# A change to a kernel

A Trainium2 kernel in Tile. Each change is traced through the code before it is run; then its result is given, and at the end why.

## The inputs

From the reference program:

~~~python
D_MODEL = 1024
BATCH = 1
SEQ = 512
DEPTH = 1
CONV_CH = D_MODEL
CONV_WIDTH = 31
N_HEADS = 16
HEAD_DIM = 64
ATTN_DIM = N_HEADS * HEAD_DIM
DILATION_GROUPS = ((128, 1), (512, 4), (2048, 16))
ATTN_BLOCK = 128
D_FF = 2816
FFN_CONV_WIDTH = 3
EPS = 1e-6
SPLITS = (2 * CONV_CH, 2 * CONV_CH + ATTN_DIM, 2 * CONV_CH + 2 * ATTN_DIM, 2 * CONV_CH + 3 * ATTN_DIM)
IN_COLS = 2 * CONV_CH + 3 * ATTN_DIM + 2 * D_MODEL
DEPTH_2 = 2
CHUNK = 64
Q_BLOCK = 128
N_MIXERS = 3
HEAD_DIM_2 = D_MODEL // N_HEADS
INNER = N_HEADS * HEAD_DIM_2
IDX_HEADS = 8
IDX_DIM = 64
TOPK_MAX = 256
DIFF_HEADS = N_HEADS // 2
DIFF_DIM = HEAD_DIM_2
ROPE_THETA = 10000.0
LN_EPS = 1e-5
RMS_EPS = 1e-5
ALPHA = (2.0 * DEPTH_2) ** 0.25
BETA = (8.0 * DEPTH_2) ** -0.25
A_IN = 4 * INNER + IDX_HEADS * IDX_DIM + IDX_HEADS + IDX_DIM
B_IN = 4 * INNER
C_IN = 4 * INNER
_drawn_inputs = setup_inputs
def setup_inputs(seed=0):
    out = dict(first_inputs(seed))
    for name, value in second_inputs(seed + 1).items():
        if name != "x":
            out[name + "_2"] = value
    return out
def setup_inputs(seed=0):
    import zlib
    import numpy as np
    out = dict(_drawn_inputs(seed))
    spreads = {}
    factors = {'gate_b': 8.0, 'conv_b': 3.847, 'q_norm_g': 3.914, 'k_norm_g': 3.407, 'ffn_conv_b': 3.867}
    for name, (base, spread) in spreads.items():
        noise = np.random.default_rng([zlib.crc32(name.encode()), seed]).standard_normal(out[name].shape)
        drawn = base * np.exp(spread * noise) if base else spread * noise
        out[name] = __import__('jax').numpy.asarray(drawn.astype(out[name].dtype))
    for name, factor in factors.items():
        out[name] = (out[name] * factor).astype(out[name].dtype)
    return out
~~~

## The kernel

This version passes the check below. Parts that the changes do not touch are left out, as marked.

~~~python
import math
from contextlib import ExitStack, contextmanager
import numpy as np
import concourse.bass as bass
import concourse.tile as tile
from concourse import mybir
from concourse._compat import with_exitstack
F32 = mybir.dt.float32
F32R = mybir.dt.float32r
I32 = mybir.dt.int32
AF = mybir.ActivationFunctionType
OP = mybir.AluOpType
AX = mybir.AxisListType
PSUM = bass.MemoryType.PSUM
S = 512
D = 1024
ND = D // 128
NT = S // 128
# ... lines 19 to 21 left out
CW = 31
TOPK = 128
NEG = -1.0e30
OUTSIDE = -3.0e38
TAKEN = -2.0e38
ALPHA = float(np.float32((2.0 * 2) ** 0.25))
# ... lines 28 to 34 stand in the diff
    inv = (1.0 / (np.float32(10000.0) ** (np.arange(0, dim, 2, dtype=np.float32) / np.float32(dim)))).astype(np.float32)
    ang = np.arange(S, dtype=np.float32)[:, None] * inv[None, :]
    cos, sin = np.cos(ang).astype(np.float32), np.sin(ang).astype(np.float32)
    place = np.concatenate([np.arange(0, 16), np.arange(32, 48), np.arange(16, 32), np.arange(48, 64)])
# ... lines 39 to 43 left out
class Weights:
    def __init__(self, tc, pool, load_ahead, split_ahead):
        self.tc, self.nc, self.pool = tc, tc.nc, pool
        self.blocks, self.raw, self.parts = [], {}, {}
        self.load_ahead, self.split_ahead = load_ahead, split_ahead
        self.at = self.loaded = self.split = 0
    def add(self, w, row, nk, col, n=128, kind="plain"):
        self.blocks.append((w, row, nk, col, n, kind))
    def load_one(self):
        i = self.loaded
        w, row, nk, col, n, kind = self.blocks[i]
        t = self.pool.tile([128, 8 * 128], F32, name="wraw", bufs=self.load_ahead)
        v = t[:, :nk * n].rearrange("p (k c) -> p k c", k=nk)
        self.nc.sync.dma_start(v, w[row:row + nk * 128, col:col + n].rearrange("(k p) c -> p k c", p=128))
        self.raw[i] = v
        self.loaded += 1
    def split_one(self):
# ... lines 61 to 64 left out
        hi = self.pool.tile([128, 8 * 128], F32R, name="whi", bufs=self.split_ahead + 2)
# ... lines 66 to 70 left out
        elif kind == "rope":
            pieces = []
            for half in range(2):
                def dst(t):
                    return t[:, :nk * n].rearrange("p (k f t d) -> p f k t d", f=2, t=2, d=16)[:, half]
                src = r.rearrange("p k c -> p (k c)").rearrange("p (k t f d) -> p f k t d", t=2, f=2, d=16)[:, half]
                pieces.append((dst(hi), dst(lo), src))
        else:
            pieces = [(hv[:, :, 64:72], lv[:, :, 64:72], r[:, :, 0:8])]
            for half in range(2):
# ... lines 81 to 83 left out
                src = r[:, :, 8:72].rearrange("p k (t f d) -> p f k t d", t=2, f=2)[:, half]
# ... lines 85 to 109 left out
def model_kernel(ctx: ExitStack, tc: tile.TileContext, x, norm1_g, w_in, gate_b, conv_w, conv_b, conv_norm_g,
                 w_conv_out, q_norm_g, k_norm_g, w_attn_out, w_out, norm2_g, w_up, ffn_conv_w, ffn_conv_b,
                 w_down, w_in_a, w_out_a, w_in_b, w_out_b, ln_g, ln_b, rope_c, rope_s, out, dbg=None):
    nc = tc.nc
    x, out = x[0], out[0]
    w_in, w_conv_out, w_attn_out, w_out, w_up, w_down = (t[0] for t in (w_in, w_conv_out, w_attn_out, w_out, w_up, w_down))
    w_in_a, w_out_a, w_in_b, w_out_b = (t[0] for t in (w_in_a, w_out_a, w_in_b, w_out_b))
    const = ctx.enter_context(tc.tile_pool(name="const", bufs=1))
    wpool = ctx.enter_context(tc.tile_pool(name="wpool", bufs=1))
    keep = ctx.enter_context(tc.tile_pool(name="keep", bufs=1))
    psum = ctx.enter_context(tc.tile_pool(name="psum", bufs=1, space=PSUM))
    def ps(tag, bufs):
        return psum.tile([128, S], F32, name=tag, bufs=bufs)
    def ps_proj():
        return ps("pj", 2)
    def ps_s():
        return ps("s", 2)
    def ps_t():
        return ps("pt", 3)
    def ps_o():
        return ps("o", 1)
    def f32(t):
        return t.bitcast(F32)
    @contextmanager
    def later(n):
        at = tc.cur_priority
# ... lines 136 to 139 left out
    no_sync = mybir.DependencyInfo(mybir.DependencyClass.NoSync, mybir.DependencyReason.DATA)
    def act(o, i, func, **kw):
        ins = nc.scalar.activation(o, i, func, **kw).ins
        if ordered["load"] is not None:
            tc.add_manual_dep(ins, ordered["load"].name, no_sync)
        ordered["since"].append(ins)
    def act_tables(name):
        ordered["load"], since = None, ordered["since"]
        ordered["since"] = []
        if name is not None:
            ordered["load"] = nc.scalar.preload_act_table_set(name).ins
            for ins in since:
                tc.add_manual_dep(ordered["load"], ins.name, no_sync)
    LN_EXP = "natural_log_exp_and_others"
    def dump(name, tiles):
        if dbg and name in dbg:
            for c, t in enumerate(tiles):
                nc.sync.dma_start(dbg[name][128 * c:128 * c + 128, :], t)
    ctx.enter_context(tc.manual_schedule(engines={mybir.EngineType.PE}))
# ... lines 159 to 165 stand in the diff
    nc.vector.memset(eps5, LN_EPS)
    one_col = const.tile([128, 1], F32, name="one_col")
    nc.vector.memset(one_col, 1.0)
    ones_d = const.tile([128, 128], F32R, name="ones_d")
    ones_h = const.tile([128, 128], F32R, name="ones_h")
    zero128 = const.tile([128, 128], F32, name="zero128")
    nc.vector.memset(zero128, 0.0)
    nc.vector.tensor_scalar(ones_d, zero128, 1.0 / D, None, op0=OP.add)
    nc.vector.tensor_scalar(ones_h, zero128, 2.0 / D, None, op0=OP.add)
    ones_b = const.tile([128, 128], F32R, name="ones_b")
    nc.vector.tensor_scalar(ones_b, zero128, 0.0, None, op0=OP.add)
    for r in range(2):
        a = slice(64 * r, 64 * r + 64)
        nc.vector.tensor_scalar(ones_b[a, a], zero128[a, a], 1.0 / 64, None, op0=OP.add)
# ... lines 180 to 186 stand in the diff
    for c in range(ND):
        for j in range(3):
# ... lines 189 to 195 stand in the diff
        for i in range(f0 + (f0 > 0), min(f0 + n + 1, NF)):
            W.add(w_up, 0, 8, FF + 128 * i)
            W.add(w_up, 0, 8, 128 * i)
        for c in range(ND):
            W.add(w_down, 128 * f0, n, 128 * c)
    W.add(w_in_a, 0, 8, 4608, 72, "wiki")
    for j in range(4):
        W.add(w_in_a, 0, 8, 4096 + 128 * j, 128, "rope")
    def add_heads2(c):
        W.add(w_in_a, 0, 8, 128 * c, 128, "rope")
        W.add(w_in_a, 0, 8, 1024 + 128 * c, 128, "rope")
        W.add(w_in_a, 0, 8, 2048 + 128 * c)
    def add_gates(w, cs):
        for c in cs:
            W.add(w, 0, 8, 3072 + 128 * c)
    add_gates(w_in_a, range(ND))
    for c in range(ND):
# ... lines 213 to 223 stand in the diff
    def ps_any():
        if not banks["wide"]:
            return ps_proj()
        banks["at"] += 1
        return ps_proj() if banks["at"] % 4 < 2 else ps_s()
    class Product:
        def __init__(self, w, row, nk, col, acts, done, n=128, t0=0):
            self.a = (w, row, col)
            self.nk, self.acts, self.done, self.n, self.t0 = nk, acts, done, n, t0
            self.p = None
            self.left = nk
        def chunk(self, k):
            if self.p is None:
                self.hv, self.lv = W.next(*self.a)
                self.p = ps_any()
            first, last = self.left == self.nk, self.left == 1
            self.left -= 1
            o = self.p[:self.n, :S - self.t0]
            ah, al = self.acts[k]
            ah, al = ah[:, self.t0:], al[:, self.t0:]
            nc.tensor.matmul(o, self.hv[:, k, :], ah, start=first, stop=False)
            nc.tensor.matmul(o, self.hv[:, k, :], al, start=False, stop=False)
            nc.tensor.matmul(o, self.lv[:, k, :], ah, start=False, stop=last)
            if last:
                self.done(self.p)
    class Stream:
        def __init__(self):
            self.todo, self.due, self.count = [], [], 0
        def add(self, *a, **kw):
            p = Product(*a, **kw)
            self.todo += [(p, k) for k in range(p.nk)]
        def together(self, *prods):
            for k in range(prods[0].nk):
                self.todo += [(p, k) for p in prods]
        def skewed(self, *prods):
            for p in prods:
                self.todo += [(p, k) for k in range(p.nk - 1)]
            self.todo += [(p, p.nk - 1) for p in prods]
        def after(self, n, fn):
            self.due.append((self.count + n, fn))
        def pull(self, n):
            while n > 0 and self.todo:
                p, k = self.todo.pop(0)
                self.count += 1
                p.chunk(k)
                n -= 1
                self.run_due()
            self.count += n
            self.run_due()
# ... lines 273 to 277 left out
        def finish(self):
            self.pull(len(self.todo))
            self.run_due(every=True)
    pe = Stream()
    def act_pair(pool, tag, bufs):
        h = pool.tile([128, S], F32R, name=tag + "h", bufs=bufs)
        l = pool.tile([128, S], F32R, name=tag + "l", bufs=bufs)
        return h, l
    def sum_over_channels(pool, t, ones, p):
        h, l = act_pair(pool, "st", 2)
        nc.scalar.copy(h, t)
# ... lines 289 to 364 stand in the diff
    def values(o, v, r, parts, kts, first, last):
        for i, kt in enumerate(kts):
            h, l, at = parts[kt]
            n = S - 128 * kt
            for j, t in enumerate((h, l)):
                nc.tensor.matmul(o[:, 128 * kt:], v[:, kt, r], t[:, at:at + n], start=first and i == 0 and j == 0,
                                 stop=last and i == len(kts) - 1 and j == 1, skip_group_check=True)
# ... lines 372 to 376 left out
    def queries(pool, src, scale=1.0, bufs=2):
# ... lines 378 to 395 left out
    class HeadPair:
# ... lines 397 to 412 left out
        def turn(self, r, group):
            pt = ps_t()
            h, l = act_pair(self.pool, "PT", 3)
            at = 0
            for kt in group:
                self.parts[r, kt] = (h, l, at)
                for qt in range(kt, NT):
                    k0 = OFF[qt] + 128 * (qt - kt if self.backwards else kt)
                    nc.tensor.transpose(pt[:, at:at + 128], self.P[r][:, k0:k0 + 128], ident)
                    at += 128
            nc.scalar.copy(h[:, :at], pt[:, :at])
            nc.vector.tensor_sub(l[:, :at], pt[:, :at], f32(h)[:, :at])
        def weigh(self, r, group):
            first, last = group == GROUPS[0], group == GROUPS[-1]
# ... lines 427 to 436 left out
        def widen(self):
            pass
        def denominators(self):
            pass
    class SoftmaxPair(HeadPair):
        def __init__(self, tmps, pool, qk, v, bias, finish, scale=1.0):
# ... lines 443 to 451 left out
        def widen(self):
            rinv = self.pool.tile([128, 2, NT], F32, name="rinv", bufs=2)
            nc.vector.reciprocal(rinv, self.den)
            self.wide = tmp(self.tmps).rearrange("p (t r d) -> p t r d", t=NT, r=2)
            nc.vector.tensor_copy(self.wide, rinv.rearrange("p r t -> p t r")[:, :, :, None].to_broadcast([128, NT, 2, 64]))
# ... lines 457 to 462 left out
        def ended(self):
            self.finish(self.f, self.rb)
    class StickPair(HeadPair):
        backwards = True
        def __init__(self, tmps, pool, qk, v, finish):
            super().__init__(tmps, pool, qk, v)
            self.finish = finish
        def weights(self, r, qt, n, sc, pp):
            nc.vector.tensor_add(sc[:, :128], sc[:, :128], before)
            rest, left = (self.pool.tile([128, S], F32, name=t, bufs=2)[:, :n - 1] for t in ("rest", "left"))
            act(rest, sc[:, :n - 1], AF.Sigmoid, scale=-1.0)
            act(pp, sc, AF.Sigmoid)
            nc.vector.tensor_tensor_scan(left, rest, rest, 1.0, op0=OP.mult, op1=OP.bypass)
# ... lines 476 to 512 stand in the diff
            for t in range(NT):
                t0 = 128 * (NT - 1 - t if backwards else t)
                nc.tensor.transpose(pt[:, 128 * t:128 * t + 128], raw[:, t0:t0 + 128], ident)
            v = pool.tile([128, NT, 2, 128], F32R, name="v", bufs=2)
            vq = v.rearrange("p t r (j d) -> p t (r j) d", d=64)
            h, l = vq[:, :, 0::3, :], vq[:, :, 1:3, :]
            src = pt.rearrange("p (t r d) -> p t r d", t=NT, r=2)
            nc.scalar.copy(h, src)
            nc.vector.tensor_sub(l, src, f32(h))
            put(v)
# ... lines 523 to 529 stand in the diff
    hf = {}
    def up(i):
        us = {}
        def done(j):
            def fn(p):
# ... lines 535 to 544 left out
        def both():
            ug, uv = us[NF + i], us[i]
            th = fpool[0].tile([128, S], F32, name="th", bufs=2)
# ... lines 548 to 555 left out
    def down(part):
        f0, n = FF_PARTS[part]
        acts = [hf.pop(i) for i in range(f0, f0 + n)]
        def done(c):
            def fn(p):
# ... lines 561 to 569 left out
        for pr in up(i):
            pe.skewed(pr)
        pe.pull(len(pe.todo))
    with tc.tile_pool(name="mix1", bufs=1) as mix1:
        dist = mix1.tile([128, S], F32, name="dist")
        lnc = mix1.tile([128, S], F32, name="lnc")
        with tc.tile_pool(name="setup", bufs=1) as su:
# ... lines 577 to 583 left out
            for m in (3, 15):
                nc.vector.tensor_scalar(ti, dist_i, m, None, op0=OP.bitwise_and)
                nc.vector.tensor_scalar(t1, ti, 0.0, None, op0=OP.is_equal)
# ... lines 587 to 589 left out
            nc.vector.tensor_scalar(lnc, t1, 0.0, NEG, op0=OP.is_equal, op1=OP.mult)
            for m in (2, 3):
                nc.vector.tensor_scalar(t2, t1, float(m), math.log(m), op0=OP.is_equal, op1=OP.mult)
# ... lines 593 to 606 stand in the diff
        def gate_done(c, t):
            def done(p):
                act(t, p, AF.Tanh, bias=gate_half[:, c:c + 1], scale=0.5)
                tga[c] = t
            return done
        with tc.tile_pool(name="loop1", bufs=1) as lp:
            act_tables("exp_and_others")
            banks["wide"] = True
            def glu(c):
                t = tmp(lp)
# ... lines 617 to 634 stand in the diff
                    def norm(raw, h, l):
                        pn = ps_t()
                        nc.tensor.matmul(pn, ones_b, h, start=True, stop=False)
                        nc.tensor.matmul(pn, ones_b, l, start=False, stop=True)
                        r = tmp(lp)
                        act(r, pn, AF.Ln, bias=eps6)
                        act(r, r, AF.Exp, scale=-0.5)
                        nc.vector.scalar_tensor_tensor(raw, raw, g, r, op0=OP.mult, op1=OP.mult)
                        qk[j] = (queries, keys)[j](lp, raw)
                    def done(p):
                        raw = tmp(lp)
                        nc.scalar.copy(raw, p)
                        sq = tmp(lp)
                        nc.scalar.activation(sq, p, AF.Square)
                        h, l = act_pair(lp, "st", 1)
                        nc.vector.tensor_copy(h, sq)
                        nc.vector.tensor_sub(l, sq, f32(h))
                        pe.after(6, lambda: norm(raw, h, l))
                    return done
                pe.add(w_in, 0, 8, 2048 + 128 * c, hT, normed(0, qg8))
                pe.add(w_in, 0, 8, 3072 + 128 * c, hT, normed(1, kg))
# ... lines 656 to 662 stand in the diff
                for r in range(2):
                    b = lp.tile([128, S], F32, name="B", bufs=2)
                    slope = 2.0 ** (-8.0 * (2 * c + r + 1) / NH)
                    nc.vector.scalar_tensor_tensor(b, dist, -float(np.float32(slope)), lnc, op0=OP.mult, op1=OP.add)
                    B.append(b)
                qk = heads.pop(c)
                return SoftmaxPair(lp, lp, (qk[0], qk[1]), lambda: qk["v"], lambda r, qt: B[r][:, 384 - 128 * qt:], finish1(c))
            def stream1(c):
                if c + 2 < ND:
                    heads1(c + 2)
                elif c + 2 == ND:
                    act_tables(None)
                    for i in range(3):
                        t = mix1.tile([128, S], F32, name="tg0", bufs=3)
                        pe.add(w_in, 0, 8, 5120 + 128 * i, hT, gate_done(i, t))
            act_tables(LN_EXP)
# ... lines 679 to 694 stand in the diff
                    nc.scalar.activation(ssum, accs[c], AF.Square)
# ... lines 696 to 704 stand in the diff
            aS = []
            for c in range(ND):
                t = accs[c]
                nc.vector.scalar_tensor_tensor(t, t, cg_half[:, c:c + 1], rc, op0=OP.mult, op1=OP.mult)
# ... lines 709 to 743 stand in the diff
                xr = mp.tile([128, NT, 128], F32, name="xr", bufs=2)
                nc.sync.dma_start(xr, x[:, 128 * c:128 * c + 128].rearrange("(t p) c -> p t c", p=128))
                px = ps_t()
                for t in range(NT):
                    nc.tensor.transpose(px[:, 128 * t:128 * t + 128], xr[:, t, :], ident)
                xc = kept()
                nc.scalar.copy(xc, px)
                x1.append(xc)
            def x1_done(c):
                def done(p):
                    xc = x1[c]
                    nc.vector.tensor_add(xc, xc, p)
                    t = mp.tile([128, S], F32, name="th", bufs=3)
# ... lines 757 to 763 left out
                    else:
                        sq = mp.tile([128, S], F32, name="th", bufs=3)
# ... lines 766 to 772 left out
            prods = [Product(w_out, 0, 8, 128 * c, sS, x1_done(c)) for c in range(ND)]
# ... lines 774 to 778 left out
            pn = ps_t()
# ... lines 780 to 788 left out
    with tc.tile_pool(name="ffn", bufs=1) as fp:
        fpool.append(fp)
        pe.pull(8)
        for part, (f0, n) in enumerate(FF_PARTS):
            for i in range(f0 + 1, min(f0 + n + 1, NF)):
                run(i)
            prods = down(part)
# ... lines 796 to 800 left out
    def gates(w, col, acts, gs, cs):
        def done(c):
            def fn(p):
# ... lines 804 to 806 left out
                if c in waiting:
                    waiting.pop(c)()
# ... lines 809 to 822 left out
    gs, og, waiting = {}, [], {}
    outs = []
    class Outward:
        def __init__(self, w, og, xin, i, last):
            self.xin, self.i, self.last = xin, i, last
            self.es, self.ys = [], []
            self.prods = [Product(w, 0, 8, 128 * c, og, self.done(c)) for c in range(ND)]
            self.begun = 0
        def early(self):
# ... lines 832 to 837 stand in the diff
                h, l = self.xin[c]
                nc.vector.scalar_tensor_tensor(e, f32(h), ALPHA, p, op0=OP.mult, op1=OP.add)
                nc.vector.scalar_tensor_tensor(e, f32(l), ALPHA, e, op0=OP.mult, op1=OP.add)
                self.es.append(e)
# ... lines 842 to 861 left out
        def shift(self, c):
# ... lines 863 to 867 left out
            else:
                sq = self.pool.tile([128, S], F32, name="sq", bufs=3)
                nc.scalar.activation(sq, es[c], AF.Square)
# ... lines 871 to 873 left out
                    eng.tensor_add(s1, s1, es[c])
                eng.tensor_add(s2, s2, sq)
        def run(self, pool):
# ... lines 877 to 886 stand in the diff
            sum_over_channels(pool, self.s1, ones_d, p1)
            sum_over_channels(pool, self.s2, ones_d, p2)
            mu = self.part
            nc.scalar.copy(mu, p1)
            nc.scalar.activation(var, p1, AF.Square)
            nc.vector.tensor_sub(var, p2, var)
            act(var, var, AF.Ln, bias=eps5)
# ... lines 894 to 915 left out
    with tc.tile_pool(name="dsa", bufs=1) as dp:
# ... lines 917 to 931 left out
        heads = {}
# ... lines 933 to 941 left out
        gprods = gates(w_in_a, 3072, xS, gs, range(ND))
        banks["wide"] = False
        with tc.tile_pool(name="idx", bufs=1) as xp:
# ... lines 945 to 947 left out
            def wiki(p):
# ... lines 949 to 955 left out
                def turn():
                    pt = ps_t()
                    for t in range(NT):
                        nc.tensor.transpose(pt[:, 8 * t:8 * t + 8], wiT[:, 128 * t:128 * t + 128], ident[:8, :8])
                    nc.vector.tensor_scalar(wi.rearrange("p a b -> p (a b)"), pt[:, :8 * NT], 8.0 ** -0.5, None, op0=OP.mult)
# ... lines 961 to 969 left out
            score = xp.tile([128, 1280], F32, name="score")
# ... lines 971 to 1001 left out
        with tc.tile_pool(name="loop2", bufs=1) as lp:
            for g in gprods[3:]:
                pe.skewed(g)
# ... lines 1005 to 1011 stand in the diff
                        nc.vector.tensor_mul(rb, gs[c], rb)
                    nc.vector.tensor_mul(f, f, rb)
                    gated(dp, og, f, c, c in gs)
                return finish
            def pair2(c):
                qk = heads.pop(c)
                return SoftmaxPair(dp, lp, (qk[0], qk[1]), lambda: qk["v"],
                                   lambda r, qt: maskb[:, OFF[qt]:OFF[qt] + 128 * (qt + 1)], finish2(c), 0.125)
            def stream2(c):
                if c + 2 < ND:
                    heads2(c + 2)
# ... lines 1023 to 1029 stand in the diff
            xS = outs[0].run(np_)
        dump("x3", [f32(h) for h, l in xS])
    with tc.tile_pool(name="stick", bufs=1) as dp:
        heads = {}
        gs.clear()
# ... lines 1035 to 1041 stand in the diff
        def heads3(lp, c):
            qk = heads[c] = {}
            def parted(j):
                def done(p):
                    qk[j] = keys(lp, p[:, ::-1]) if j else queries(lp, p, 0.125)
                return done
            pe.add(w_in_b, 0, 8, 128 * c, xS, parted(0))
            pe.add(w_in_b, 0, 8, 1024 + 128 * c, xS, parted(1))
            value_tiles(lp, w_in_b, 2048 + 128 * c, xS, lambda t: qk.__setitem__("v", t), backwards=True)
        with tc.tile_pool(name="loop3", bufs=1) as lp:
            act_tables("sigmoid_and_others")
            def pair3(c):
                qk = heads.pop(c)
                return StickPair(lp, lp, (qk[0], qk[1]), lambda: qk["v"], lambda f: gated(dp, og, f, c, False))
# ... lines 1056 to 1070 stand in the diff
        with tc.tile_pool(name="ln3", bufs=1) as np_:
            outs[1].run(np_)
_INS = ["x", "norm1_g", "w_in", "gate_b", "conv_w", "conv_b", "conv_norm_g", "w_conv_out", "q_norm_g", "k_norm_g",
        "w_attn_out", "w_out", "norm2_g", "w_up", "ffn_conv_w", "ffn_conv_b", "w_down", "w_in_a_2", "w_out_a_2",
        "w_in_b_2", "w_out_b_2", "ln_g_2", "ln_b_2"]
def kernel(**inputs):
# ... lines 1077 to 1082 left out
    for name, a in given:
        arrays[f"in_{name}_dram"] = a
        args.append(nc.dram_tensor(f"in_{name}_dram", a.shape, mybir.dt.from_np(a.dtype), kind="ExternalInput").ap())
    args.append(nc.dram_tensor("out_0_dram", (1, S, D), F32, kind="ExternalOutput").ap())
# ... lines 1087 to 1090 left out
~~~

## The check

Each version is built for the chip and then run in the instruction-level simulator with its race detector on. The run must end, and the outputs must be finite and agree with the reference within bounds. A version can fail by a data race, a semaphore race, a deadlock, NaN or inf, wrong values, a read of memory that it has not written, or a refusal by the build. The simulator fills memory that was never written with NaN and refuses most reads of bytes that still belong to an earlier tile. Tile gives a tile its slot at its first write; tiles of one tag take their slots in the order in which the code first writes them, while other ready work may be reordered; a deadlock over slots is found when the kernel is built.

## Change 1, to the kernel above

~~~diff
--- before.py
+++ after.py
@@ -28,7 +28,15 @@
 EPS = 1e-6
 LN_EPS = 1e-5
 OFF = (0, 128, 384, 768)
-LEAD = 42
+LEAD = (36, 36, 36)
+LATE = 2
+BEHIND = 6
+YB = 28
+GATES3 = ((0, 0), (6, 6), (6, 6), (6, 6), (6, 6), (6, 6), (6, 6), (6, 8))
+P12, P13, P14 = (1, 1, 1, 1, 1, 1, 1, 1, 1, 3), (1, 1, 1, 1, 1, 2, 1, 1, 1, 3), (1, 1, 1, 1, 1, 2, 1, 2, 1, 3)
+PULLS = ((P12, P12),) * 3
+FIRST = (2, 2, 3, 5)
+DRAIN = (4, 1, 1, 2, 1, 1, 3)
 FF_PARTS = ((0, 8), (8, 8), (16, 6))
 def rope_constants():
     dim = 64
@@ -159,7 +167,7 @@
     jp = const.tile([128, 128], I32, name="jp")
     nc.gpsimd.iota(jp, pattern=[[1, 128]], base=0, channel_multiplier=-1)
     ident = const.tile([128, 128], F32, name="ident")
-    nc.vector.tensor_scalar(ident, jp, 0.0, None, op0=OP.is_equal)
+    nc.gpsimd.tensor_scalar(ident, jp, 0.0, None, op0=OP.is_equal)
     eps6 = const.tile([128, 1], F32, name="eps6")
     nc.vector.memset(eps6, EPS)
     eps5 = const.tile([128, 1], F32, name="eps5")
@@ -180,7 +188,7 @@
     before = const.tile([128, 128], F32, name="before")
     nc.gpsimd.iota(jp, pattern=[[1, 128]], base=-127, channel_multiplier=1)
     nc.vector.tensor_scalar(before, jp, 0.0, NEG, op0=OP.is_le, op1=OP.mult)
-    W = Weights(tc, wpool, load_ahead=3, split_ahead=2)
+    W = Weights(tc, wpool, load_ahead=2, split_ahead=2)
     for c in range(ND):
         W.add(w_in, 0, 8, 1024 + 128 * c)
         W.add(w_in, 0, 8, 128 * c)
@@ -189,7 +197,7 @@
             W.add(w_in, 0, 8, 2048 + 1024 * j + 128 * c)
     for c in range(2 * ND):
         W.add(w_in, 0, 8, 5120 + 128 * c)
-    for w in (w_conv_out, w_attn_out, w_out):
+    for w in (w_attn_out, w_conv_out, w_out):
         for c in range(ND):
             W.add(w, 0, 8, 128 * c)
     for f0, n in FF_PARTS:
@@ -213,11 +221,11 @@
         add_heads2(c)
     for c in range(ND):
         W.add(w_out_a, 0, 8, 128 * c)
-    add_gates(w_in_b, range(6))
+    add_gates(w_in_b, range(GATES3[1][0]))
     for c in range(ND):
         for j in range(3):
             W.add(w_in_b, 0, 8, 1024 * j + 128 * c)
-    add_gates(w_in_b, range(6, ND))
+        add_gates(w_in_b, range(*GATES3[c]))
     for c in range(ND):
         W.add(w_out_b, 0, 8, 128 * c)
     banks = {"wide": False, "at": 0}
@@ -289,76 +297,79 @@
         nc.vector.tensor_sub(l, t, f32(h))
         nc.tensor.matmul(p, ones, h, start=True, stop=False)
         nc.tensor.matmul(p, ones, l, start=False, stop=True)
-    NV = 82
+    def kept():
+        return keep.tile([128, S], F32, name="S8", bufs=ND)
+    NV = 74
     vec = const.tile([128, NV], F32, name="vec")
     cw = const.tile([128, ND, CW], F32, name="cw")
     fw = const.tile([128, 4, 2 * NF], F32, name="fw")
+    g1 = const.tile([128, ND], F32, name="g1")
+    hT = []
     with tc.tile_pool(name="rows", bufs=1) as rows:
+        act_tables(LN_EXP)
+        g1r = rows.tile([ND, 128], F32, name="g1r")
+        nc.sync.dma_start(g1r, norm1_g[0].rearrange("(a b) -> a b", b=128))
         xt = []
         for t in range(NT):
             xq = rows.tile([128, D], F32, name=f"xt{t}")
             nc.sync.dma_start(xq, x[128 * t:128 * t + 128, :])
             xt.append(xq)
-        vr = rows.tile([NV, 128], F32, name="vr")
-        r0 = 0
-        for src, n in ((norm1_g[0], 8), (gate_b[0], 16), (conv_b[0], 8), (conv_norm_g[0], 8), (norm2_g[0], 8),
-                       (ln_g.rearrange("a b -> (a b)"), 16), (ln_b.rearrange("a b -> (a b)"), 16)):
-            nc.scalar.dma_start(vr[r0:r0 + n, :], src.rearrange("(a b) -> a b", b=128))
-            r0 += n
-        for i, src in enumerate((q_norm_g, k_norm_g)):
-            for j in range(2):
-                nc.scalar.dma_start(vr[80 + i:81 + i, 64 * j:64 * j + 64], src)
-        cr = rows.tile([CW, D], F32, name="cr")
-        nc.scalar.dma_start(cr, conv_w[0])
-        fr = rows.tile([88, 2, 128], F32, name="fr")
-        for j in range(3):
-            nc.scalar.dma_start(fr[44 * (j % 2):44 * (j % 2) + 44, j // 2, :], ffn_conv_w[0][j].rearrange("(a b) -> a b", b=128))
-        nc.scalar.dma_start(fr[44:88, 1, :], ffn_conv_b[0].rearrange("(a b) -> a b", b=128))
+        W.load_one()
+        W.load_one()
+        p = ps_o()
+        nc.tensor.transpose(p[:, :ND], g1r, ident[:ND, :ND])
+        nc.vector.tensor_copy(g1, p[:, :ND])
+        ms = rows.tile([128, NT], F32, name="ms")
+        rs = rows.tile([128, NT], F32, name="rs")
+        sq = rows.tile([128, D], F32, name="sq")
+        px = [ps_proj(), ps_proj(), ps_s(), ps_s(), ps_t(), ps_t(), ps_t(), ps_o()]
+        for t in range(NT):
+            nc.scalar.activation(sq, xt[t], AF.Square, accum_out=ms[:, t:t + 1])
+            act(rs[:, t:t + 1], ms[:, t:t + 1], AF.Ln, bias=eps6, scale=1.0 / D)
+            act(rs[:, t:t + 1], rs[:, t:t + 1], AF.Exp, scale=-0.5)
+            nc.vector.tensor_scalar(xt[t], xt[t], rs[:, t:t + 1], None, op0=OP.mult)
+            for c in range(ND):
+                nc.tensor.transpose(px[c][:, 128 * t:128 * t + 128], xt[t][:, 128 * c:128 * c + 128], ident)
+        for c in range(ND):
+            h, l = act_pair(keep, "A", ND)
+            nc.scalar.activation(h, px[c], AF.Copy, scale=g1[:, c:c + 1])
+            nc.vector.scalar_tensor_tensor(l, px[c], g1[:, c:c + 1], f32(h), op0=OP.mult, op1=OP.subtract)
+            hT.append((h, l))
+    vr, fr, cr = kept()[:NV, :128], kept()[:88, :256].rearrange("p (a b) -> p a b", a=2), [kept()[:CW, :] for _ in range(2)]
+    for j in range(2):
+        nc.sync.dma_start(cr[j], conv_w[0][:, 512 * j:512 * j + 512])
+    r0 = 0
+    for src, n in ((gate_b[0], 16), (conv_b[0], 8), (conv_norm_g[0], 8), (norm2_g[0], 8),
+                   (ln_g.rearrange("a b -> (a b)"), 16), (ln_b.rearrange("a b -> (a b)"), 16)):
+        nc.sync.dma_start(vr[r0:r0 + n, :], src.rearrange("(a b) -> a b", b=128))
+        r0 += n
+    for i, src in enumerate((q_norm_g, k_norm_g)):
+        for j in range(2):
+            nc.sync.dma_start(vr[r0 + i:r0 + 1 + i, 64 * j:64 * j + 64], src)
+    for j in range(3):
+        nc.sync.dma_start(fr[44 * (j % 2):44 * (j % 2) + 44, j // 2, :], ffn_conv_w[0][j].rearrange("(a b) -> a b", b=128))
+    nc.sync.dma_start(fr[44:88, 1, :], ffn_conv_b[0].rearrange("(a b) -> a b", b=128))
+    cb, g2, lng, lnb, kg = vec[:, 16:24], vec[:, 32:40], vec[:, 40:56], vec[:, 56:72], vec[:, 73:74]
+    gate_half = const.tile([128, 16], F32, name="gate_half")
+    cg_half = const.tile([128, 8], F32, name="cg_half")
+    qg8 = const.tile([128, 1], F32, name="qg8")
+    def columns():
+        p = ps_t()
+        for c in range(ND):
+            nc.tensor.transpose(p[:, CW * c:CW * c + CW], cr[c // 4][:, 128 * (c % 4):128 * (c % 4) + 128], ident[:CW, :CW])
+        nc.vector.tensor_scalar(cw.rearrange("p a b -> p (a b)"), p[:, :ND * CW], 0.5, None, op0=OP.mult)
         p = ps_t()
         nc.tensor.transpose(p[:, :NV], vr, ident[:NV, :NV])
         nc.vector.tensor_copy(vec, p[:, :NV])
-        p = ps_t()
-        for c in range(ND):
-            nc.tensor.transpose(p[:, CW * c:CW * c + CW], cr[:, 128 * c:128 * c + 128], ident[:CW, :CW])
-        nc.vector.tensor_scalar(cw.rearrange("p a b -> p (a b)"), p[:, :ND * CW], 0.5, None, op0=OP.mult)
+        nc.vector.tensor_scalar(gate_half, vec[:, 0:16], 0.5, None, op0=OP.mult)
+        nc.vector.tensor_scalar(cg_half, vec[:, 24:32], 0.5, None, op0=OP.mult)
+        nc.vector.tensor_scalar(qg8, vec[:, 72:73], 0.125, None, op0=OP.mult)
         p = ps_t()
         for j in range(2):
             nc.tensor.transpose(p[:, 88 * j:88 * j + 88], fr[:, j, :], ident[:88, :88])
         pv = p[:, :176].rearrange("p (a b) -> p a b", a=4)
         nc.vector.tensor_copy(fw[:, :, :NF], pv[:, :, :NF])
         nc.vector.tensor_scalar(fw[:, :, NF:], pv[:, :, NF:], 0.5, None, op0=OP.mult)
-        g1 = vec[:, 0:8]
-        cb = vec[:, 24:32]
-        g2 = vec[:, 40:48]
-        lng = vec[:, 48:64]
-        lnb = vec[:, 64:80]
-        gate_half = const.tile([128, 16], F32, name="gate_half")
-        nc.vector.tensor_scalar(gate_half, vec[:, 8:24], 0.5, None, op0=OP.mult)
-        cg_half = const.tile([128, 8], F32, name="cg_half")
-        nc.vector.tensor_scalar(cg_half, vec[:, 32:40], 0.5, None, op0=OP.mult)
-        qg8 = const.tile([128, 1], F32, name="qg8")
-        nc.vector.tensor_scalar(qg8, vec[:, 80:81], 0.125, None, op0=OP.mult)
-        kg = vec[:, 81:82]
-        act_tables(LN_EXP)
-        ms = rows.tile([128, NT], F32, name="ms")
-        rs = rows.tile([128, NT], F32, name="rs")
-        sq = rows.tile([128, D], F32, name="sq")
-        for t in range(NT):
-            nc.scalar.activation(sq, xt[t], AF.Square, accum_out=ms[:, t:t + 1])
-            act(rs[:, t:t + 1], ms[:, t:t + 1], AF.Ln, bias=eps6, scale=1.0 / D)
-            act(rs[:, t:t + 1], rs[:, t:t + 1], AF.Exp, scale=-0.5)
-            nc.vector.tensor_scalar(xt[t], xt[t], rs[:, t:t + 1], None, op0=OP.mult)
-        hT = []
-        for c in range(ND):
-            p = ps_t()
-            for t in range(NT):
-                nc.tensor.transpose(p[:, 128 * t:128 * t + 128], xt[t][:, 128 * c:128 * c + 128], ident)
-            h, l = act_pair(keep, "A", ND)
-            nc.scalar.activation(h, p, AF.Copy, scale=g1[:, c:c + 1])
-            nc.vector.scalar_tensor_tensor(l, p, g1[:, c:c + 1], f32(h), op0=OP.mult, op1=OP.subtract)
-            hT.append((h, l))
-    def kept():
-        return keep.tile([128, S], F32, name="S8", bufs=ND)
     def tmp(pool):
         return pool.tile([128, S], F32, name="tmp", bufs={"dsa": 6, "loop1": 6, "loop3": 4}[pool.name])
     GROUPS = ((0,), (1, 3), (2,))
@@ -476,37 +487,39 @@
             nc.vector.tensor_mul(pp[:, 1:], pp[:, 1:], left)
         def ended(self):
             self.finish(self.f)
-    def pair_loop(pair, stream_of):
-        def slot(head, turns, weighs, widen):
-            def step(fn, n):
+    def pair_loop(pair, stream_of, pulls, last=lambda: None):
+        def slot(head, turns, weighs, widen, pulls):
+            def step(fn):
                 if fn is not None:
                     fn()
-                    pe.pull(n)
+                    pe.pull(pulls.pop(0))
+            pulls = list(pulls)
             score = [lambda qt=qt: head[0].scores(head[1], qt) for qt in range(NT)] if head else [None] * NT
-            step(score[0], 1)
-            step(turns[0], 1)
-            step(score[1], 1)
-            step(turns[1], 1)
-            step(score[2], 1)
-            step(turns[2], 1)
-            step(weighs[0], 1)
-            step(score[3], 1)
-            step(weighs[1], 1)
-            step(weighs[2], 1)
-            pe.pull(2)
-            step(widen, 0)
-        nothing = [None] * 3
-        turns = weighs = nothing
+            step(score[0])
+            step(turns[0])
+            step(score[1])
+            step(turns[1])
+            step(score[2])
+            step(turns[2])
+            step(weighs[0])
+            step(score[3])
+            step(weighs[1])
+            step(weighs[2])
+            if widen:
+                widen()
+        turns = weighs = [None] * 3
         for c in range(ND):
             stream_of(c)
             pr = pair(c)
             for r in range(2):
-                slot((pr, r), turns, weighs, pr.widen if r else None)
+                slot((pr, r), turns, weighs, pr.widen if r else None, pulls[r] if c or r else FIRST)
                 turns = [(lambda g=g, r=r, pr=pr: pr.turn(r, g)) for g in GROUPS]
                 if r:
                     turns[2] = lambda pr=pr: (pr.turn(1, GROUPS[2]), pr.denominators())
                 weighs = [(lambda g=g, r=r, pr=pr: pr.weigh(r, g)) for g in GROUPS]
-        slot(None, turns, weighs, None)
+        last()
+        pe.pull(DRAIN[0])
+        slot(None, turns, weighs, None, DRAIN[1:])
     def value_tiles(pool, w, col, acts, put, backwards=False):
         def turn(raw):
             pt = ps_t()
@@ -523,7 +536,7 @@
         def done(p):
             raw = tmp(pool)
             nc.scalar.activation(raw, p[:, ::-1] if backwards else p, AF.Copy, scale=0.5)
-            pe.after(2, lambda: turn(raw))
+            pe.after(6, lambda: turn(raw))
         pe.add(w, 0, 8, col, acts, done)
     x1, xg, xS, fpool = [], [], [], []
     rc2 = keep.tile([128, S], F32, name="rc2")
@@ -593,14 +606,16 @@
                 nc.vector.tensor_add(lnc, lnc, t2)
         o32 = mix1.tile([128, ND, S], F32, name="o32")
         apads, accs = [], []
-        def conv_pair(c0):
-            for c in (c0, c0 + 1):
+        def conv(cs, behind=None):
+            for c in cs:
                 accs.append(kept())
             for j in range(CW):
-                for c in (c0, c0 + 1):
+                for c in cs:
                     a = apads[c][:, j:j + S]
                     if j == 0:
-                        nc.vector.tensor_scalar(accs[c], a, cw[:, c, 0:1], cb[:, c:c + 1], op0=OP.mult, op1=OP.add)
+                        ins = nc.vector.tensor_scalar(accs[c], a, cw[:, c, 0:1], cb[:, c:c + 1], op0=OP.mult, op1=OP.add).ins
+                        if behind is not None:
+                            tc.add_manual_dep(ins, behind.name, no_sync)
                     else:
                         nc.vector.scalar_tensor_tensor(accs[c], a, cw[:, c, j:j + 1], accs[c], op0=OP.mult, op1=OP.add)
         tga = {}
@@ -617,18 +632,23 @@
                 def gate(p):
                     act(t, p, AF.Tanh, scale=0.5)
                 def val(p):
-                    ap_ = lp.tile([128, CW - 1 + S], F32, name="apad", bufs=5)
+                    early = c < ND - LATE
+                    ap_ = (lp if early else mix1).tile([128, CW - 1 + S], F32, name="apad", bufs=4 if early else LATE)
                     nc.gpsimd.memset(ap_[:, :CW - 1], 0.0)
                     nc.vector.scalar_tensor_tensor(ap_[:, CW - 1:], t, 1.0, p, op0=OP.add, op1=OP.mult)
                     apads.append(ap_)
-                    if c % 2:
+                    if early and (c % 2 or c == ND - LATE - 1):
                         with later(1500):
-                            conv_pair(c - 1)
+                            conv(range(c - c % 2, c + 1))
                 return (Product(w_in, 0, 8, 1024 + 128 * c, hT, gate), Product(w_in, 0, 8, 128 * c, hT, val))
             for c in range(ND):
-                pe.together(*glu(c))
-                pe.pull(16)
-            heads = {}
+                for pr in glu(c):
+                    pe.skewed(pr)
+                if c == 0:
+                    pe.pull(8)
+                    columns()
+                pe.pull(len(pe.todo))
+            heads, ended = {}, {}
             def heads1(c):
                 qk = heads[c] = {}
                 def normed(j, g):
@@ -656,7 +676,7 @@
                 value_tiles(lp, w_in, 4096 + 128 * c, hT, lambda t: qk.__setitem__("v", t))
             def finish1(c):
                 def finish(f, rb):
-                    nc.vector.tensor_mul(o32[:, c, :], f, rb)
+                    ended[c] = nc.vector.tensor_mul(o32[:, c, :], f, rb).ins
                 return finish
             def pair1(c):
                 B = []
@@ -679,16 +699,24 @@
             banks["wide"] = False
             heads1(0)
             heads1(1)
-            pe.pull(LEAD)
-            pair_loop(pair1, stream1)
+            pe.pull(LEAD[0])
+            pair_loop(pair1, stream1, PULLS[0])
             pe.finish()
         act_tables(None)
         with tc.tile_pool(name="mid1", bufs=1) as mp:
             banks["wide"] = True
+            oS = []
+            for c in range(ND):
+                h, l = act_pair(mp, "C", ND)
+                nc.scalar.copy(h, o32[:, c, :])
+                nc.gpsimd.tensor_sub(l, o32[:, c, :], f32(h))
+                oS.append((h, l))
             for c in range(3, 2 * ND):
                 t = mp.tile([128, S], F32, name="tga", bufs=2 * ND - 3)
                 pe.add(w_in, 0, 8, 5120 + 128 * c, hT, gate_done(c, t))
             pe.pull(8 * 6)
+            for c in range(ND - LATE, ND, 2):
+                conv(range(c, min(c + 2, ND)), ended[BEHIND])
             ssum = mp.tile([128, S], F32, name="ssum")
             for c in range(ND):
                 if c == 0:
@@ -696,9 +724,20 @@
                 else:
                     sq = mp.tile([128, S], F32, name="th", bufs=3)
                     nc.scalar.activation(sq, accs[c], AF.Square)
-                    nc.gpsimd.tensor_add(ssum, ssum, sq)
+                    (nc.gpsimd if c < 6 else nc.vector).tensor_add(ssum, ssum, sq)
+            h, l = act_pair(mp, "st", 2)
+            nc.scalar.copy(h, ssum)
+            nc.vector.tensor_sub(l, ssum, f32(h))
+            pe.finish()
+            def yb_done(c):
+                t = tga[ND + c]
+                return lambda p: nc.vector.scalar_tensor_tensor(t, t, 1.0, p, op0=OP.add, op1=OP.mult)
+            for c in range(ND):
+                pe.add(w_attn_out, 0, 8, 128 * c, oS, yb_done(c))
+            pe.pull(YB)
             pn = ps_t()
-            sum_over_channels(mp, ssum, ones_d, pn)
+            nc.tensor.matmul(pn, ones_d, h, start=True, stop=False)
+            nc.tensor.matmul(pn, ones_d, l, start=False, stop=True)
             rc = mp.tile([128, S], F32, name="rc")
             act(rc, pn, AF.Ln, bias=eps6)
             act(rc, rc, AF.Exp, scale=-0.5)
@@ -709,35 +748,26 @@
                 th = mp.tile([128, S], F32, name="th", bufs=3)
                 act(th, t, AF.Tanh)
                 nc.vector.scalar_tensor_tensor(t, th, 1.0, t, op0=OP.add, op1=OP.mult)
-                h, l = act_pair(mp, "C", ND)
+                h, l = act_pair(keep, "A", ND)
                 nc.scalar.activation(h, t, AF.Copy, scale=0.5)
                 nc.vector.scalar_tensor_tensor(l, t, 0.5, f32(h), op0=OP.mult, op1=OP.subtract)
                 aS.append((h, l))
             pe.finish()
-            oS = []
-            for c in range(ND):
-                h, l = act_pair(keep, "A", ND)
-                nc.scalar.copy(h, o32[:, c, :])
-                nc.gpsimd.tensor_sub(l, o32[:, c, :], f32(h))
-                oS.append((h, l))
+            sS = []
             def ya_done(c):
-                return lambda p: nc.vector.scalar_tensor_tensor(tga[c], tga[c], 1.0, p, op0=OP.add, op1=OP.mult)
-            for c in range(ND):
-                pe.add(w_conv_out, 0, 8, 128 * c, aS, ya_done(c))
-            pe.finish()
-            sS = []
-            def yb_done(c):
                 def done(p):
-                    th = tga[ND + c]
+                    th = tga[c]
                     nc.vector.scalar_tensor_tensor(th, th, 1.0, p, op0=OP.add, op1=OP.mult)
-                    nc.vector.tensor_add(th, th, tga[c])
+                    nc.vector.tensor_add(th, th, tga[ND + c])
                     h, l = act_pair(mp, "C", ND)
                     nc.scalar.copy(h, th)
                     nc.vector.tensor_sub(l, th, f32(h))
                     sS.append((h, l))
                 return done
-            for c in range(ND):
-                pe.add(w_attn_out, 0, 8, 128 * c, oS, yb_done(c))
+            prods = [Product(w_conv_out, 0, 8, 128 * c, aS, ya_done(c)) for c in range(ND)]
+            pe.together(*prods[:2])
+            for pr in prods[2:]:
+                pe.skewed(pr)
             pe.finish()
             ssum = mp.tile([128, S], F32, name="ssum")
             def xin(c):
@@ -832,6 +862,11 @@
             self.begun = ND - 2
             for p in self.prods[:2]:
                 pe.todo += [(p, k) for k in range(self.begun)]
+        def late(self):
+            for p in self.prods[:2]:
+                pe.todo += [(p, k) for k in range(self.begun, ND - 1)]
+            pe.todo += [(self.prods[2], k) for k in range(ND - 1)]
+            banks["wide"], banks["at"] = True, 1
         def done(self, c):
             def fn(p):
                 e = kept()
@@ -877,10 +912,8 @@
             self.pool = pool
             self.mid, self.part, self.s1, self.s2, var = (pool.tile([128, S], F32, name=n)
                                                           for n in ("mid", "part", "s1", "s2", "var"))
-            for p in self.prods[:2]:
-                pe.todo += [(p, k) for k in range(self.begun, ND - 1)]
-            pe.todo += [(p, ND - 1) for p in self.prods[:2]]
-            for p in self.prods[2:]:
+            pe.todo += [(p, ND - 1) for p in self.prods[:3]]
+            for p in self.prods[3:]:
                 pe.skewed(p)
             pe.finish()
             p1, p2 = ps_t(), ps_t()
@@ -1005,7 +1038,7 @@
             heads2(0)
             pe.finish()
             heads2(1)
-            pe.pull(LEAD - 24)
+            pe.pull(LEAD[1] - 24)
             def finish2(c):
                 def finish(f, rb):
                     if c in gs:
@@ -1023,7 +1056,7 @@
                 elif c + 2 == ND:
                     outs.append(Outward(w_out_a, og, xS, 0, False))
                     outs[0].early()
-            pair_loop(pair2, stream2)
+            pair_loop(pair2, stream2, PULLS[1], lambda: outs[0].late())
             pe.finish()
         banks["wide"] = True
         with tc.tile_pool(name="ln2", bufs=1) as np_:
@@ -1035,7 +1068,7 @@
         og = []
         gprods = gates(w_in_b, 3072, xS, gs, range(ND))
         pe.together(*gprods[:2])
-        for g in gprods[2:6]:
+        for g in gprods[2:GATES3[1][0]]:
             pe.skewed(g)
         pe.finish()
         banks["wide"] = False
@@ -1056,15 +1089,15 @@
             def stream3(c):
                 if c + 2 < ND:
                     heads3(lp, c + 2)
+                    for g in gprods[slice(*GATES3[c + 2])]:
+                        pe.skewed(g)
                 elif c + 2 == ND:
-                    for g in gprods[6:]:
-                        pe.skewed(g)
                     outs.append(Outward(w_out_b, og, xS, 1, True))
                     outs[1].early()
             heads3(lp, 0)
             heads3(lp, 1)
-            pe.pull(LEAD)
-            pair_loop(pair3, stream3)
+            pe.pull(LEAD[2])
+            pair_loop(pair3, stream3, PULLS[2], lambda: outs[1].late())
             pe.finish()
             act_tables(None)
         banks["wide"] = True
~~~

### Trace

1. Hunks in diff order.
 - Constants: `LEAD` becomes a tuple; `LATE`, `BEHIND`, `YB`, `GATES3`, `PULLS`, `FIRST`, `DRAIN` are new.
 - `ident` moves to GpSimd.
 - `wraw` goes from 3 slots to 2.
 - Weight order: `w_attn_out` before `w_conv_out`; `w_in_b` gates placed by `GATES3`.
 - Prologue: `g1` gets its own column, transposes go to eight `px` banks, `vr`/`fr`/`cr` move into `S8`, and `columns()` is deferred.
 - `pair_loop` takes pull lists; the value turn is due after 6 chunks.
 - Conv is split, with two late pads in `mix1`; glu products run one after another.
 - mid1: oS takes "C", aS takes "A", and yb precedes ya.
 - `Outward.late` queues chunks of three products; loops 2 and 3 use it.

2. Pull lists. A full slot runs 4 scores, 3 turns and 3 weighs, so 10 pops; `P12` has 10 entries summing to 12. Slot (0,0) has `None` turns and weighs, so 4 pops from `FIRST` (sum 12). The drain uses `DRAIN[0]`, then 3 turns and 3 weighs from 6 entries. No pop meets an empty list.

3. Are heads complete when a pair begins? `LEAD` 36 covers heads 0 (24 chunks, its value turn due at 30). Each trip pulls 24, so pair 1 starts at chunk 60. Heads 1 end at 48; its key norm is due at 46 and its value turn at 54. Pair c starts at 36+24c against heads ending at 24c+24 and turning at 24c+30. Loop 2 reaches 36 as 24 finished plus `LEAD[1] - 24` = 12. The keys exist in time.

4. Does the longer `raw` lifetime starve `tmp`? In loop1 the value raw comes at chunk 24 and turns at 30, while the next q raw comes at 32. `wide` is made at chunk 12 of a group and its finish runs at 21; between them come r (14), raw and sq (16), and `rb` (17). That fits six slots on the printed lines. In loop3 the raw is likewise gone before chunk 32. `queries` is left out.

5. Prologue PSUM. Tags give pj 2, s 2, pt 3, o 1: eight banks, and `px` uses all eight. `p = ps_o()` for g1 comes first; `px[7]` is first written after `tensor_copy(g1, ...)` has read that bank, which Tile orders. PE order has the g1 transpose ahead, and nothing before it needs `px`. Each bank takes four transposes into disjoint 128-column ranges, which overwrite and do not accumulate. `columns()` takes pt after the hT evacuation. No cycle.

6. Packing of `vec`: rows 16+8+8+8+16+16 = 72, then q at 72 and k at 73, so `NV = 74` is filled in every row. Slices: cb 16:24, cg 24:32, g2 32:40, lng 40:56, lnb 56:72, q 72, kg 73. All agree. `fr` gets rows 0–43 and 44–87 in both halves; `cr[c // 4]` holds columns 512j onward. g1 is now `norm1_g` alone. Are they read early? `columns()` runs after chunk 8 of c=0; the first conv follows val(1), and normed heads follow all glu. Program order puts the writes first.

7. `S8` has 8 slots: four staging tiles, then accs 0–3 in fresh slots, accs 4–7 over the staging. Their readers are the transposes in `columns()`, already issued. x1 later replaces accs, read by then in the aS loop.

8. Pads. Tiles 0–5 rotate through 4 slots in lp; pad 4 waits for conv(0,1), emitted at val(1), and pad 5 likewise. The lower priority only delays that conv; it does not depend on pad 4. Pads 6 and 7 have their own slots in `mix1`, which outlives lp. The early condition fires at c=1, 3, 5; `range(6, 8, 2)` gives one late conv of 6 and 7, so `accs` indices stay in order. `ended[6]` is set by then, and the added edge runs DVE to DVE, forward.

9. Glu weights: gate column 1024+128c is consumed first, then 128c, as added. The attention order is also matched: 16 gates, then attn, conv, out. `yb_done` reads `tga[ND + c]` at definition; the preceding `pe.finish()` has run all gates.

10. mid1 slots. aS enters "A" over hT; the last hT readers are the gate products finished at that `pe.finish()`. sS enters "C" over oS; `pe.finish()` after the aS loop ends all yb reads. `h, l` of `ssum` feed `pn` before the aS loop rebinds them. tga names 3..15 are 13 tiles for 13 slots.

11. Space. mid1 carries two pads of 542·4 = 2168 bytes, 4336 in all, against 4096 saved in `wraw`: about 240 bytes more, before padding. In loop1 one extra pad costs less than the saving. The total cannot be formed.

12. Outward. In loop 2 backlog at c=6 is 12 chunks of heads 7, then 12 early chunks, first pulled in slot (6,1). `og[5]` is finished by the last weigh of slot (6,0). Loop 3: gates 6 and 7 join at c=5, after heads 7 in both W and `todo`; trip 6 ends heads 7 and pulls 12 gate chunks, trip 7 pulls the last 4 and the 12 early ones. `late()` uses k=6, and pair 6 ended in slot (7,0).

13. Banks: products 0 and 1 hold both pj. `at = 1` makes the next call `at` 2, so product 2 takes s after the last scores. Product 3 takes s, 4 and 5 pj after 0 and 1 finish, 6 and 7 s. Drain turns use pt and weighs use o. No bank is awaited by its own holder.

14. Three products hold three of four `whi` slots. Could a split running two ahead jam? If the left-out `next` asks for blocks 3 and 4, block 4 waits for block 0's last matmul. PE's path there needs `og[7]` and blocks 0–2, already split; product 3 comes after product 0 ends. Since a slot is taken at first write and other ready work may pass, it is a delay, not a cycle.

15. `nc.gpsimd.tensor_scalar(ident, jp, ...)` has both operands in SBUF; the Trainium skill bars GpSimd from PSUM. Its next iota over `jp` is a hazard Tile tracks. Two early `load_one` calls match 2 `wraw` slots.

16. Weighing. No certain fault was found. The riskiest new access is product 2's early start across weight slots and the s bank, closed by `late()` running after the last scores and product 3 being queued behind products 0–2. The residual risk is unseen space and the left-out body of `Weights`. The forecast is a pass.

Verdict before the run: it passes the check (chance of passing: 80 in 100).

### Result

The version passed the check.

## Why change 1 passed

A near version deadlocked:

~~~text
DeadlockException: Deadlock detected!
Tile q1_12677 (needed by I-12679, InstActivation from kernel.py::389) is waiting for a slot of tag 'q1' (without tag= or offset=, a tile's tag is its name) of pool 'loop3' (bufs=2); all of that tag's slots are held by q1_12151, q1_12404.
Tile pj_12784 (needed by I-12785, InstMatmult from kernel.py::251) is waiting for a slot of tag 'pj' (without tag= or offset=, a tile's tag is its name) of pool 'psum' (bufs=2); all of that tag's slots are held by pj_12605, pj_12688.
[cut]
~~~

From that version to this one (the hunks that bear on the fault; 8 others are left out):

~~~diff
--- before.py
+++ after.py
@@ -33,6 +33,7 @@
 BEHIND = 6
 YB = 28
-G3 = 3
-PULLS = ((1, 1, 1, 1, 1, 1, 1, 1, 1, 3),) * 2 + ((1,1,1,1,1,2,1,1,1,3),)
+GATES3 = ((0, 0), (6, 6), (6, 6), (6, 6), (6, 6), (6, 6), (6, 6), (6, 8))
+P12, P13, P14 = (1, 1, 1, 1, 1, 1, 1, 1, 1, 3), (1, 1, 1, 1, 1, 2, 1, 1, 1, 3), (1, 1, 1, 1, 1, 2, 1, 2, 1, 3)
+PULLS = ((P12, P12),) * 3
 FIRST = (2, 2, 3, 5)
 DRAIN = (4, 1, 1, 2, 1, 1, 3)
@@ -509,5 +513,5 @@
             pr = pair(c)
             for r in range(2):
-                slot((pr, r), turns, weighs, pr.widen if r else None, pulls if c or r else FIRST)
+                slot((pr, r), turns, weighs, pr.widen if r else None, pulls[r] if c or r else FIRST)
                 turns = [(lambda g=g, r=r, pr=pr: pr.turn(r, g)) for g in GROUPS]
                 if r:
~~~

The place where the near version stopped is loop 3's lookahead. `queries(pool, src, scale=1.0, bufs=2)` keeps two pairs, so heads c+2 can write its queries only after pair c's last scores. PE runs in code order under `manual_schedule`.

With `P12`, pair c starts at chunk 36+24c and reaches `score[3]` of its second slot after 12+7 more, at 24c+55. The query product of heads c+2 ends at 24c+56, and its value product, the third `pj` user, begins at 24c+65. The scores therefore come first. `PULLS = ((P12, P12),) * 3` and `pulls[r]` hold that balance.

The near version pulled 13 a slot in loop 3, 26 a pair against 24 added, if its gate chunks were queued behind heads 7 as they are here (the lines that use `G3 = 3` are not printed). Pair 5 starts at 36+25+4·26 = 165; its last `score[3]` follows 13+8 more, after chunk 186. On that count the value product of heads 7 begins at chunk 185, so its matmul stands ahead of those scores on PE. That fits the message: `q1` waits on two held slots, and a matmul waits for `pj` with both banks held, likely by heads 7's query and key products. The rule, that a slot is reused only after its last reader, shows in the message; the body of `queries` is left out.

On a chip. No chip run of this version is shown, and a pass in the simulator leaves that open.

The trace in hindsight. Step 3 decided it: "Pair c starts at 36+24c" recounts correctly and fixes the pace. It was tested only for heads arriving late. The opposite danger, running so far ahead that `q1` and `pj` block each other, was checked for `tmp` in step 4, the pads in step 8, the `late()` banks in step 13 and the weight slots in step 14, but never for the two query slots where the near version died. The pass still follows, since 24c+55 lies before 24c+65.

Step 14 rested on the left-out body of `W.next`, step 11 on a space total that cannot be formed, and step 4 partly on the left-out `queries`. The result settles the space doubt and the weight-slot doubt for the build.

To carry over. When a change alters how many queued matmul chunks are pulled per step, compare pulls per trip with chunks added per trip, and check at the last trips that no product needing a held PSUM bank is issued before the reads that free its predecessors' destination slots.
